# A change to a kernel

A Trainium2 kernel in raw Bass. Each change is traced through the code before it is run; then its result is given, and at the end why.

## The inputs

From the reference program:

~~~python
D_MODEL = 1024
BATCH = 1
SEQ = 512
DEPTH = 1
MEM_LEN = 256
N_ATT_HEADS = 8
ATT_HEAD_DIM = 64
ATT_WIDTH = N_ATT_HEADS * ATT_HEAD_DIM
N_RWKV_HEADS = 8
RWKV_HEAD_DIM = 64
RWKV_WIDTH = N_RWKV_HEADS * RWKV_HEAD_DIM
MIX_WIDTH = ATT_WIDTH + RWKV_WIDTH
MOBA_BLOCK = 256
MOBA_TOP_BLOCKS = 3
MOBA_Q_CHUNK = 16
DECAY_LORA = 64
ICLR_LORA = 64
VRES_LORA = 32
GATE_LORA = 128
RWKV_GN_EPS = 64e-5
N_MEM_HEADS = 4
MEM_HEAD_DIM = D_MODEL // N_MEM_HEADS
N_EXPERTS = 32
N_EXPERT_GROUPS = 8
EXPERTS_PER_GROUP = N_EXPERTS // N_EXPERT_GROUPS
TOP_K = 2
D_EXPERT = 512
MOE_ROW_BLOCK = 128
LN_EPS = 1e-5
RMS_EPS = 1e-6
NEG_INF = -1e30
DEEPNORM_ALPHA = (2 * DEPTH) ** 0.25
DEEPNORM_BETA = (8 * DEPTH) ** -0.25
SHIFT_COLS = 3 * RWKV_WIDTH + DECAY_LORA + ICLR_LORA + GATE_LORA
IN_COLS = 3 * ATT_WIDTH + SHIFT_COLS
RWKV_SPLITS = (RWKV_WIDTH, 2 * RWKV_WIDTH, 3 * RWKV_WIDTH, 3 * RWKV_WIDTH + DECAY_LORA, 3 * RWKV_WIDTH + DECAY_LORA + ICLR_LORA)
~~~

The reference program's inputs, by name, type and shape:

~~~text
x: float32 [1, 512, 1024]
mem: float32 [1, 256, 1024]
w_in: float32 [1, 1024, 3328]
w_in_vres: float32 [0, 1024, 32]
mu_shift: float32 [1, 1792]
mu_vres: float32 [0, 32]
w0: float32 [1, 512]
w_decay_up: float32 [1, 64, 512]
a0: float32 [1, 512]
w_iclr_up: float32 [1, 64, 512]
v0: float32 [0, 512]
w_vres_up: float32 [0, 32, 512]
w_gate_up: float32 [1, 128, 512]
k_k: float32 [1, 512]
k_a: float32 [1, 512]
r_k: float32 [1, 8, 64]
lnx_g: float32 [1, 512]
lnx_b: float32 [1, 512]
attn_out_g: float32 [1, 512]
w_out: float32 [1, 1024, 1024]
w_mem_q: float32 [1, 1024, 1024]
w_mem_kv: float32 [1, 1024, 2048]
w_mem_o: float32 [1, 1024, 1024]
w_router: float32 [1024, 32]
b_router: float32 [32]
w_exp_gate: float32 [1, 32, 1024, 512]
w_exp_up: float32 [1, 32, 1024, 512]
w_exp_down: float32 [1, 32, 512, 1024]
ln_g: float32 [1, 3, 1024]
ln_b: float32 [1, 3, 1024]
~~~

## The kernel

This version passes the check below. Parts that the changes do not touch are left out, as marked.

~~~python
from contextlib import ExitStack
import concourse.bass as bass
from concourse import mybir
ALU = mybir.AluOpType
ACT = mybir.ActivationFunctionType
F32 = mybir.dt.float32
I32 = mybir.dt.int32
U32 = mybir.dt.uint32
AX_X = mybir.AxisListType.X
P = 128
S = 512
D = 1024
KT = D // P
NT = S // P
MEM = 256
MT = MEM // P
# ... lines 17 to 19 left out
NJ = W // P
# ... lines 21 to 24 left out
NE = 32
# ... lines 26 to 29 left out
CAP = 64
WARM = 8
UNREAD = (26, 6, 8)
TOP_K = 2
OFF = 1 << 12
# ... lines 35 to 38 left out
ALPHA = 2.0 ** 0.25
# ... lines 40 to 49 left out
def hybrid_decoder_trunk(nc, x, x_t, mem_t, params, w_in, w_decay_up, w_iclr_up, w_gate_up, w_out, w_mem_q, w_mem_kv, w_mem_o, w_router,
                         b_router, w_exp_gate, w_exp_up, w_exp_down, ln_g, ln_b, out):
    ctx = ExitStack()
    with ctx:
        def sb(name, shape, dt=F32):
            return ctx.enter_context(nc.sbuf_tensor(name, shape, dt))
        def sem(name):
            return ctx.enter_context(nc.semaphore(name))
# ... lines 58 to 63 left out
        def link(eng, ins):
            name, step = {id(nc.vector): ("dve", dve_step), id(nc.scalar): ("act", act_step),
                          id(nc.gpsimd): ("pool", pool_step)}[id(eng)]
            steps[name] += 1
            ins.then_inc(step, 1)
            eng.wait_ge(step, steps[name])
        tpair = ctx.enter_context(nc.psum_tensor("tpair", [P, 2, 512], F32))
        cpair = ctx.enter_context(nc.psum_tensor("cpair", [P, 2, 512], F32))
        bank = ([tpair[:, i, :] for i in range(2)] + [cpair[:, i, :] for i in range(2)]
                + [ctx.enter_context(nc.psum_tensor(f"bank{i}", [P, 512], F32)) for i in range(4, 8)])
        ident = sb("ident", [P, P])
        blkones = sb("blkones", [P, P])
# ... lines 76 to 101 left out
        half = [slice(0, 64), slice(64, 128)]
# ... lines 103 to 123 left out
        def load_group(eng, g, held=None):
# ... lines 125 to 134 left out
                    sem(f"ln{i}_{n}") for n in ("here", "added", "var_done", "rooted", "centred", "shifted"))
# ... lines 136 to 166 left out
        with A:
# ... lines 168 to 181 left out
            with A1:
# ... lines 183 to 205 left out
                AV_EARLY = 3
# ... lines 207 to 220 left out
                    return tile_of(vf, j) if kind == "V" else {"K": kf, "R": rf}[kind][:, j, :]
# ... lines 222 to 419 left out
                                nc.vector.scalar_tensor_tensor(d, chunked(z) if kind == "V" else z, cols[:, i:i + 1], d,
                                                               ALU.mult, ALU.add).then_inc(shifted, 1)
# ... lines 422 to 435 left out
            with A2:
# ... lines 437 to 552 left out
                with nc.Block() as block:
# ... lines 554 to 589 left out
                    def _(pe):
# ... lines 591 to 762 left out
                        def fill(r):
                            for f, part in fill_units[fill_at[r]:fill_at[r + 1]]:
# ... lines 765 to 771 left out
                                dst, cs = fill_bank(f), slice(i * P, (i + 1) * P)
# ... lines 773 to 873 left out
                    def _(act):
                        def copy(dst, src, **kw):
                            return nc.scalar.activation(dst, src, ACT.Copy, **kw)
                        def level_read(n, k):
# ... lines 878 to 882 left out
                            wide = 2 * CH if k < 4 else CH
# ... lines 884 to 935 left out
                        def fill(r):
                            for f in fills_ending(r):
# ... lines 938 to 941 left out
                                src, kw = fill_bank(f)[:, :], {}
                                if kind == "gate":
                                    dst, kw = mixT[:, NJ + i, :], dict(scale=col("lnx_g", i))
                                elif kind == "K":
                                    dst = kmT[:, 2 * i:2 * i + 2, :].rearrange("p a m -> p (a m)")
                                elif kind == "V":
                                    dst = vm[:, i % MT, (i // MT) * 512:(i // MT + 1) * 512]
                                else:
                                    dst = {"AV": av, "AQ": qT, "AK": kT}[kind][:, i, :]
# ... lines 951 to 1187 left out
                        residual(7)
        nc.clear_and_free_semaphores(part_sems)
# ... lines 1190 to 1201 stand in the diff
        lists_at = sb("lists", [P, SLOT // 2])
        ls = Lists(lists_at)
# ... lines 1204 to 1210 stand in the diff
        xgt = sb("xgt", [P, 2, D])
        xg, xrow = xgt[:, 0, :], xgt[:, 1, :].rearrange("p (b c) -> p b c", b=2)
        def slots_of(dve, ls):
            for k in range(TOP_K):
                rows = slice(k * NT, (k + 1) * NT)
# ... lines 1216 to 1218 left out
        def token_columns(pe, ls, blk):
            for k in range(TOP_K):
                pe.wait_ge(hits_done, blk * TOP_K + (k + 1))
                for t in range(NT):
# ... lines 1223 to 1244 stand in the diff
            return [flat[:, 0:HALF], flat[:, HALF:SLOT]]
        places = (halves(ring2[:, 0:SLOT]) + halves(ring2[:, SLOT:2 * SLOT]) + halves(ring2[:, 2 * SLOT:3 * SLOT])
# ... lines 1247 to 1252 left out
        place_in = [sem(f"place_in{i}") for i in range(NPL)]
# ... lines 1254 to 1260 left out
        for n, (e, kind, h) in enumerate(products):
# ... lines 1262 to 1266 left out
        def load_piece(eng, n):
            e, i, h = stream[n]
            eng.dma_start(places[n % NPL], expert_w[i][e][:, h * HALF:(h + 1) * HALF]).then_inc(place_in[n % NPL], 16)
# ... lines 1270 to 1272 left out
        with B:
            def sB(name, shape, dt=F32):
                return B.enter_context(nc.sbuf_tensor(name, shape, dt))
# ... lines 1276 to 1284 left out
            ms_full, ms_max, mp_done, mp_norm = sem("ms_full"), sem("ms_max"), sem("mp_done"), sem("mp_norm")
            mpt_full, mpt_read, mo_full, mo_read = sem("mpt_full"), sem("mpt_read"), sem("mo_full"), sem("mo_read")
# ... lines 1287 to 1300 left out
            pair = sB("pair", [P, NT, NGRP, 6])
            g8 = sB("g8", [P, 3, NT, NGRP])
            t1c = sB("t1c", [P, 4, NT])
# ... lines 1304 to 1310 stand in the diff
            ones = sB("ones", [P, P])
            xs_rows = nc.dram_tensor("xs_rows", (S, D), F32, kind="Internal").ap()
            n2 = Norm(1)
            mo2_full = sem("mo2_full")
            route_consts = sem("route_consts")
            router_here, xs_out = sem("router_here"), sem("xs_out")
            t2_full, t2_act, t2_dve = sem("t2_full"), sem("t2_act"), sem("t2_dve")
            lg_full, lg_read, lt_full, aff_done = sem("lg_full"), sem("lg_read"), sem("lt_full"), sem("aff_done")
            oh_both, gates_done = sem("oh_both"), sem("gates_done")
            oh_done, rk_full, ids_done = sem("oh_done"), sem("rk_full"), sem("ids_done")
            flat = "p a b -> p (a b)"
        PE_LAST = (LAST - 1, LAST)
        extra = sb("extra", [P, HALF])
# ... lines 1324 to 1329 stand in the diff
        hs = sb("hs", [P, DE])
        hb, sil = hs[0:CAP, :], hs[CAP:P, :]
        hT = sb("hT", [P, 2, FT, CAP])
# ... lines 1333 to 1339 stand in the diff
        y_out = [sem(f"y_out{s}") for s in range(2)]
        xgt_full, xgt_read, w_read = sem("xgt_full"), sem("xgt_read"), sem("w_read")
        sil_done, h_done = sem("sil_done"), sem("h_done")
        ht_full, ht_read, y_scaled = sem("ht_full"), sem("ht_read"), sem("y_scaled")
        comb_done, comb_full, comb_read = sem("comb_done"), sem("comb_full"), sem("comb_read")
        y_read, acc_full = [sem(f"y_read{i}") for i in range(NT)], sem("acc_full")
        mean_done, square_done, rows_sum = sem("mean_done"), sem("square_done"), sem("rows_sum")
        out_done = sem("out_done")
        f_end, f_cols, f_x, f_out = sem("f_end"), sem("f_cols"), sem("f_x"), sem("f_out")
# ... lines 1349 to 1356 stand in the diff
        ln3 = free[6].rearrange("p (h d) -> p h d", h=2)
        spare = free[7].rearrange("p (b d) -> p b d", b=2)
        x3 = [yb[t][:, 0, :] for t in range(NT)]
# ... lines 1360 to 1365 stand in the diff
        def down_read(eng, e):
# ... lines 1367 to 1379 stand in the diff
        with nc.Block() as block:
            @block.sync
            def _(sp):
# ... lines 1383 to 1391 left out
                def routing():
# ... lines 1393 to 1403 left out
                    def rows_out(t):
                        sp.wait_ge(n2.shifted, t + 1)
                        sp.dma_start(xs_rows[t * P:(t + 1) * P, :], x1[:, t, :]).then_inc(xs_out, 16)
# ... lines 1407 to 1422 left out
                def experts():
                    sp.wait_ge(asked, 1)
                    load_piece(sp, NPL - 3)
                    sp.wait_ge(xg_here[0], 16)
                    sp.wait_ge(ids_done, 2)
                    sp.wait_ge(gates_done, 1)
                    sp.dma_start(kept_rows[:, :], ls.kept).then_inc(lists_out, 16)
                    sp.wait_ge(tabs_done, 1)
# ... lines 1431 to 1437 left out
                        piece_here(sp, n - 4)
                        load_piece(sp, n)
# ... lines 1440 to 1445 stand in the diff
                            for i in range(3):
                                for h in range(2):
# ... lines 1448 to 1462 stand in the diff
                    sp.wait_ge(out_done, 16 * NT)
                memory()
                routing()
                experts()
            @block.gpsimd
            def _(pool):
# ... lines 1469 to 1480 stand in the diff
                    link(pool, pool.iota(from_last[:, :], pattern=[[-1, NGRP]], base=NGRP, channel_multiplier=0,
                                         allow_small_or_imprecise_dtypes=True))
                    link(pool, pool.iota(ls.thresholds[:, :], pattern=[[CAP, S // CAP - 1]], base=CAP,
                                         channel_multiplier=0, allow_small_or_imprecise_dtypes=True))
                    link(pool, pool.memset(ones[:, :], 1.0))
                    pool.affine_select(out=before[:, :], in_=ones[:, :], compare_op=ALU.is_gt, fill=0.0, base=0,
                                       pattern=[[1, P]], channel_multiplier=-1).then_inc(route_consts, 1)
                    pool.wait_ge(route_consts, 1)
                    pool.wait_ge(lg_full, 2)
                    link(pool, pool.memset(xg[:, :], 0.0))
                    pool.wait_ge(oh_both, 2)
                    wide = [P, TOP_K, NT, NE]
# ... lines 1493 to 1506 stand in the diff
                    limit = pool.alloc_register(name="limit")
                    limits = pool.alloc_register(name="limits")
                    pool.reg_mov(limits, 0)
                    zero_i, one_f = halfp[:, 0:1].bitcast(I32), halfp[:, 1:2]
                    def below(rows):
                        pool.reg_add(limit, limits, rows - 1)
                        return limit
                    def gather(dst, idx):
                        return pool.indirect_dma_start(dst, None, xs_rows[:, :],
# ... lines 1516 to 1561 stand in the diff
            def _(pe):
                def product(h):
# ... lines 1564 to 1643 left out
                def routing():
# ... lines 1645 to 1706 left out
                    pe.wait_ge(ids_done, 1)
                    token_columns(pe, ls, 0)
# ... lines 1709 to 1715 stand in the diff
                        if first:
                            return nc.tensor.matmul(dst, src, ident[rows, rows], start=True, stop=True)
                        return nc.tensor.transpose(dst, src, ident[rows, rows])
# ... lines 1719 to 1753 left out
                    def down(e):
                        pe.wait_ge(ht_read, e + 1)
                        if e and e < LAST:
                            pe.wait_ge(y_scaled, e)
# ... lines 1758 to 1776 left out
                        down(e)
                    def before():
# ... lines 1779 to 1785 stand in the diff
                            turned_tokens(xf, half[0]).then_inc(f_t, 1)
                            pe.wait_ge(f_xt, g)
# ... lines 1788 to 1807 left out
                    hidden(f)
# ... lines 1809 to 1815 stand in the diff
                            for k in range(TOP_K if t == 2 else 1):
                                last = nc.tensor.matmul(bank[acc[t][hf]][:, :], ident[:, :],
                                                        yb[t][:, k, hf * 512:(hf + 1) * 512],
# ... lines 1819 to 1827 left out
                    pe.wait_ge(y_scaled, LAST)
                    combined(0, 0, True)
                    combined(1, 0, True)
                    pe.wait_ge(y_scaled, NE)
# ... lines 1832 to 1842 left out
            def _(act):
# ... lines 1844 to 1886 left out
                def routing():
# ... lines 1888 to 1907 left out
                    nc.scalar.activation(sa[:, 1, 0:NT - 1, :].rearrange("p t e -> p (t e)"),
                                         bank[1][:, 0:(NT - 1) * NE], ACT.Sigmoid).then_inc(aff_done, 1)
# ... lines 1910 to 1912 left out
                def experts():
# ... lines 1914 to 1917 left out
                    def silu(e):
                        gu_read(act, e)
                        nc.scalar.activation(sil, bank[1 + e % 3][0:CAP, :], ACT.Silu).then_inc(sil_done, 1)
                    def first_rows(e):
                        if e >= 2:
# ... lines 1923 to 1931 stand in the diff
                    act.wait_ge(tabs_done, 1)
# ... lines 1933 to 1938 stand in the diff
                            for a in range(2):
                                nc.scalar.activation(combT[:, a, :], bank[6 + a][:, :], ACT.Copy).then_inc(comb_read, 1)
# ... lines 1941 to 1946 stand in the diff
                        with act.Fori(0, NE) as e:
                            g = turn_of(blk, e)
# ... lines 1949 to 1951 left out
                            act.wait_ge(f_cols, g * 4)
                            for h in range(2):
                                nc.scalar.activation(xrow[half[h], 0, :], xf[half[0], h * 512:(h + 1) * 512], ACT.Copy,
                                                     scale=coefc[half[0], :]).then_inc(f_xr, 1)
                            act.wait_ge(f_gu, g)
                            nc.scalar.activation(sil, bank[1][0:CAP, :], ACT.Silu).then_inc(f_sil, 1)
                    more = further_blocks(act, before, body)
                    act.wait_ge(f_end, more * NE + 1)
# ... lines 1960 to 1968 stand in the diff
                    nc.scalar.activation(nmean[:, 0:1], eps[:, :], ACT.Sqrt)
                    unscaled(e)
                    unscaled(f)
                    for t in range(NT):
# ... lines 1973 to 1981 left out
                        nc.scalar.activation(rstd[:, t:t + 1], total[:, t, 2:3], ACT.Sqrt, bias=eps[:, :], scale=1.0 / D)\
                            .then_inc(n3.rooted, 1)
# ... lines 1984 to 1987 left out
            def _(dve):
# ... lines 1989 to 2009 left out
                def routing():
# ... lines 2011 to 2064 left out
                    for k, done in ((2, oh_done), (0, oh_both), (1, oh_both)):
                        V.tensor_tensor(oh[:, k, :, :].rearrange("p t (g i) -> p t g i", i=EPG),
                                        gsel.unsqueeze(3).to_broadcast(g4),
# ... lines 2068 to 2073 stand in the diff
                                              .to_broadcast(wide), ALU.mult))
                    link(dve, V.tensor_reduce(ls.place[:, :], ohr[:, :, :, :].rearrange("p k t e -> p (k t) e"), AX_X,
                                              ALU.add))
                    slots_of(dve, ls)
                    link(dve, V.tensor_tensor(w4[:, :, :, :].rearrange("p k t i -> p k (t i)"),
# ... lines 2079 to 2092 stand in the diff
                                              ALU.add))
                    link(dve, V.tensor_reduce(ls.most_f[:, :], ls.counts[:, :], AX_X, ALU.max))
                    link(dve, V.tensor_scalar(ls.blk_f[:, :], ls.thresholds[:, :], ls.most_f[:, 0:1], None, ALU.is_lt))
                    link(dve, V.tensor_reduce(ls.most_f[:, :], ls.blk_f[:, :], AX_X, ALU.add))
                    link(dve, V.tensor_copy(more_i[:, :], ls.most_f[:, :]))
# ... lines 2098 to 2112 stand in the diff
                    def hidden(e):
                        dve.wait_ge(sil_done, e + 1)
                        V.tensor_tensor(hb, bank[1 + e % 3][CAP:P, :], sil, ALU.mult).then_inc(h_done, 1)
                    def turned(e):
                        dve.wait_ge(ht_full, e + 1)
                        V.tensor_copy(hT[:, e % 2, :, :].rearrange("p k c -> p (k c)"), bank[4][:, 0:FT * CAP])\
                            .then_inc(ht_read, 1)
# ... lines 2120 to 2130 stand in the diff
                        turned(e)
                        out_rows(e)
# ... lines 2133 to 2138 stand in the diff
                    def body(blk):
                        dve.wait_ge(f_end, turn_of(blk, 0))
# ... lines 2141 to 2148 stand in the diff
                            V.tensor_tensor(hb, bank[1][CAP:P, :], sil, ALU.mult).then_inc(f_h, 1)
                            dve.wait_ge(f_ht, g)
# ... lines 2151 to 2153 left out
                            dve.wait_ge(f_cols, g * 4)
# ... lines 2155 to 2157 left out
                    further_blocks(dve, before, body)
                    for e in PE_LAST:
# ... lines 2160 to 2166 stand in the diff
                            dve.wait_ge(rows_sum, t + 1)
                            dve.wait_ge(acc_full, t + 1)
                            for hf in range(2):
                                v = x3[t][:, hf * 512:(hf + 1) * 512]
                                V.scalar_tensor_tensor(v, v, 1.0, bank[acc[t][hf]][:, :], ALU.mult, ALU.add,
                                                       accum_out=total[:, t, hf:hf + 1]).then_inc(n3.added, 1)
                            dve.wait_ge(n3.added, 2 * t + 2)
# ... lines 2174 to 2178 left out
                        if t == 0:
                            dve.wait_ge(n3.here, 32)
                        V.scalar_tensor_tensor(ob[t], x3[t], nmean[:, t:t + 1], ln3[:, 0, :],
                                               ALU.add, ALU.mult).then_inc(n3.centred, 1)
                    def finished(t):
                        dve.wait_ge(n3.rooted, t + 1)
                        link(dve, V.reciprocal(rstd[:, t:t + 1], rstd[:, t:t + 1]))
                        dve.wait_ge(n3.centred, t + 1)
                        V.scalar_tensor_tensor(ob[t], ob[t], rstd[:, t:t + 1], ln3[:, 1, :],
                                               ALU.mult, ALU.add).then_inc(n3.shifted, 1)
# ... lines 2189 to 2223 left out
~~~

## The check

Each version is built for the chip and then run in the instruction-level simulator with its race detector on. The run must end, and the outputs must be finite and agree with the reference within bounds. A version can fail by a data race, a semaphore race, a deadlock, NaN or inf, wrong values, a read of memory that it has not written, or a refusal by the build. The simulator fills memory that was never written with NaN and refuses most reads of bytes that still belong to an earlier tile.

## Change 1, to the kernel above

~~~diff
--- before.py
+++ after.py
@@ -1190,12 +1190,13 @@
         nc.all_engine_barrier()
         ring2 = sb("ring2", [P, 3 * SLOT])
         class Lists:
-            KEPT = 905
+            KEPT = 904
             def __init__(self, flat):
                 self.kept = flat[:, 0:self.KEPT]
                 self.sel_rows = flat[:, 0:768].rearrange("p (k t f e) -> p k t f e", k=TOP_K, t=NT, f=3)
-                self.caps, self.place, self.row_off = flat[:, 768:896], flat[:, 896:904], flat[:, 904:905]
+                self.caps, self.place = flat[:, 768:896], flat[:, 896:904]
                 self.hit = flat[:, 1024:2048].rearrange("p (r c) -> p r c", c=2 * CAP)
+                self.erow = flat[:, 1024:1024 + NE]
                 self.counts, self.thresholds = flat[:, 912:944], flat[:, 944:944 + S // CAP - 1]
                 self.blk_f, self.most_f = flat[:, 952:952 + S // CAP - 1], flat[:, 960:961]
         more_i = sb("more_i", [P, 1], I32)
@@ -1204,7 +1205,8 @@
         stats = lists_at[:, 964:964 + 12 * NT].rearrange("p (t h i) -> p t h i", t=NT, h=2)
         kept_rows = nc.dram_tensor("kept_rows", (P, Lists.KEPT), F32, kind="Internal").ap()
         lists_out, lists_back, asked = sem("lists_out"), sem("lists_back"), sem("asked")
-        tabs = sb("tabs", [P, NE, 4], I32)
+        toks = sb("toks", [P, NE], I32)
+        gates = sb("gates", [P, 2, NE])
         hits_done, tab_full, tabs_done = sem("hits_done"), sem("tab_full"), sem("tabs_done")
         place_down, tokens_known = sem("place_down"), sem("tokens_known")
         xg_here = [sem(f"xg_here{s}") for s in range(2)]
@@ -1223,22 +1225,19 @@
                     last = nc.tensor.matmul(bank[6][0:CAP, 0:NE], ls.hit[:, k * NT + t, 0:CAP], ls.sel_rows[:, k, t, 0, :],
                                             start=(k == 0 and t == 0), stop=(k == TOP_K - 1 and t == NT - 1))
             last.then_inc(tab_full, 1)
-        def row_and_gate_columns(pe, ls):
+        def gate_columns(pe, ls):
             for k in range(TOP_K):
                 for t in range(NT):
                     last = nc.tensor.matmul(bank[7][:, 0:2 * NE], ls.hit[:, k * NT + t, :],
                                             ls.sel_rows[:, k, t, 1:3, :].rearrange("p f e -> p (f e)"),
                                             start=(k == 0 and t == 0), stop=(k == TOP_K - 1 and t == NT - 1))
             last.then_inc(tab_full, 1)
-        def tokens_read(dve, n):
+        def tokens_read(dve, to, n):
             dve.wait_ge(tab_full, 2 * n - 1)
-            nc.vector.tensor_scalar(tabs[0:CAP, :, 0], bank[6][0:CAP, 0:NE], float(OFF), None, ALU.add).then_inc(tokens_known, 1)
-        def rows_and_gates_read(dve, ls, n):
+            nc.vector.tensor_scalar(to[0:CAP, :], bank[6][0:CAP, 0:NE], float(OFF), None, ALU.add).then_inc(tokens_known, 1)
+        def gates_read(dve, to, n):
             dve.wait_ge(tab_full, 2 * n)
-            nc.vector.tensor_scalar(tabs[:, :, 1], bank[7][:, 0:NE], ls.row_off[:, 0:1], None, ALU.add)
-            nc.vector.tensor_scalar(tabs[:, :, 3].bitcast(F32), bank[7][:, 0:NE], 2.0 * S - 2.0 * OFF, ALPHA, ALU.is_lt,
-                                    ALU.mult)
-            nc.vector.tensor_copy(tabs[:, :, 2].bitcast(F32), bank[7][:, NE:2 * NE]).then_inc(tabs_done, 1)
+            nc.vector.tensor_copy(to[:, :, :].rearrange("p f e -> p (f e)"), bank[7][:, 0:2 * NE]).then_inc(tabs_done, 1)
         HALF = SLOT // 2
         LAST = NE - 1
         def halves(flat):
@@ -1304,7 +1303,6 @@
             oh = sB("oh", [P, 3, NT, NE])
             wsel = sB("wsel", [P, 3, NT])
             tokv = sB("tokv", [P, NT])
-            rowv = sB("rowv", [P, TOP_K, NT])
             ohr = pmT[:, 0, 1, 0:TOP_K * NT * NE].rearrange("p (k t e) -> p k t e", k=TOP_K, t=NT)
             from_last = sB("from_last", [P, NGRP])
             before = sB("before", [P, P])
@@ -1324,6 +1322,11 @@
         places += [extra[:, :], lists_at[:, :]]
         halfp, gatec, eps, nmean = blkones[:, 0:2], blkones[:, 2:3], blkones[:, 3:4], blkones[:, 4:4 + NT]
         coefc = blkones[:, 10:11]
+        row_f, row_off, step_i = blkones[:, 11:12], blkones[:, 12:13], blkones[:, 13:14].bitcast(I32)
+        alphac, step_f = blkones[:, 52:53], blkones[:, 53:54]
+        slot_f, blk_of = blkones[:, 28:36], blkones[:, 44:52]
+        slot_at, further_at = blkones[:, 36:44].bitcast(I32), blkones[:, 54:62].bitcast(I32)
+        past = blkones[:, 64:64 + TOP_K * NT * (S // CAP - 1)].rearrange("p (r b) -> p r b", b=S // CAP - 1)
         tokc, rowc = blkones[:, 8:9].bitcast(I32), blkones[:, 9:10].bitcast(I32)
         total = blkones[:, 16:16 + 3 * NT].rearrange("p (t i) -> p t i", t=NT)
         xgT = sb("xgT", [P, KT, CAP])
@@ -1333,7 +1336,10 @@
         ye = sb("ye", [P, 2, DE])
         comb = ye[:, :, :].rearrange("p a (t c) -> p a t c", t=NT)
         combT = sb("combT", [P, 2, S])
-        y_rows = nc.dram_tensor("y_rows", (TOP_K * S * 2, D // 2), F32, kind="Internal").ap()
+        SLOTS, FURTHER = NE * CAP, (S // CAP - 1) * NE * CAP
+        y_first = nc.dram_tensor("y_first", (SLOTS, D), F32, kind="Internal").ap()
+        y_further = nc.dram_tensor("y_further", (FURTHER, D), F32, kind="Internal").ap()
+        y_half_rows = y_further.rearrange("r (h c) -> (r h) c", h=2)
         n3 = Norm(2)
         set_done, late_out = sem("set_done"), sem("late_out")
         x_done, copied = sem("x_done"), sem("copied")
@@ -1349,8 +1355,8 @@
         f_w = [sem(f"f_w{i}") for i in range(3)]
         f_t, f_xt, f_gu, f_sil, f_h = sem("f_t"), sem("f_xt"), sem("f_gu"), sem("f_sil"), sem("f_h")
         f_ht, f_hr, f_y, f_ys, f_xr = sem("f_ht"), sem("f_hr"), sem("f_y"), sem("f_ys"), sem("f_xr")
+        f_rows, f_cleared, f_zero, f_back = sem("f_rows"), sem("f_cleared"), sem("f_zero"), sem("f_back")
         both = (0, 1)
-        y_v = y_rows.rearrange("(k t h) c -> t k (h c)", k=TOP_K, h=2)
         free = [places[n % NPL] for n in range(len(stream) - NPL, len(stream) - 12)]
         yb = [free[t].rearrange("p (k d) -> p k d", k=TOP_K) for t in range(NT)]
         ob = [free[NT + t // 2][:, (t % 2) * D:(t % 2 + 1) * D] for t in range(NT)]
@@ -1360,6 +1366,8 @@
         further_piece = lambda i, h: free[2 * i + h]
         xf = free[6][:, 0:D]
         ls2 = Lists(free[8])
+        toks2 = free[9][:, 0:NE].bitcast(I32).rearrange("p (e i) -> p e i", i=1)
+        gates2 = free[9][:, NE:3 * NE].rearrange("p (f e i) -> p f e i", f=2, i=1)
         acc = ((6, 7), (3, 1), (2, 4), (5, 0))
         def gu_read(eng, e):
             eng.wait_ge(w_read, read_at[e, GU, 1])
@@ -1367,13 +1375,15 @@
             eng.wait_ge(w_read, read_at[e, DN, 1])
         def rows_out(eng):
             for s in range(2):
-                eng.wait_ge(y_out[s], 16 * (LAST - 1) // 2)
-        def further_blocks(eng, before, body):
+                eng.wait_ge(y_out[s], 32 * (LAST - 1) // 2)
+        def further_blocks(eng, before, body, after=None):
             n = eng.value_load(more_i[0:1, 0:1], min_val=0, max_val=S // CAP - 1)
             with eng.If(n > 0):
                 before()
                 with eng.Fori(1, n + 1) as blk:
                     body(blk)
+                if after:
+                    after()
             return n
         def turn_of(blk, e):
             return blk * NE + e - (NE - 1)
@@ -1440,6 +1450,11 @@
                     def before():
                         down_read(sp, LAST - 2)
                         sp.dma_start(ls2.kept, kept_rows[:, :]).then_inc(lists_back, 16)
+                        sp.wait_ge(f_cleared, 1)
+                        for b in range(S // CAP - 1):
+                            sp.dma_start(y_further[b * NE * CAP:(b + 1) * NE * CAP, :].rearrange("(r p) c -> p r c", p=P),
+                                         xf.unsqueeze(1).to_broadcast([P, NE * CAP // P, D])).then_inc(f_zero, 16)
+                        sp.wait_ge(f_zero, 16 * (S // CAP - 1))
                     def body(blk):
                         with sp.Fori(0, NE) as e:
                             sp.wait_ge(f_end, turn_of(blk, e))
@@ -1448,15 +1463,10 @@
                                     sp.dma_start(further_piece(i, h), expert_w[i][e][:, h * HALF:(h + 1) * HALF])\
                                         .then_inc(f_w[i], 16)
                     more = further_blocks(sp, before, body)
-                    rows_out(sp)
-                    sp.wait_ge(late_out, 32)
                     down_read(sp, LAST - 2)
                     sp.wait_ge(f_end, more * NE + 1)
-                    for t in range(NT):
-                        if t == 2:
-                            for h, src in enumerate((ln_g, ln_b)):
-                                sp.dma_start(ln3[:, h, :], src[0, 2:3, :].to_broadcast([P, D])).then_inc(n3.here, 16)
-                        sp.dma_start(yb[t], y_v[t * P:(t + 1) * P, :, :]).then_inc(y_read[t], 16)
+                    for h, src in enumerate((ln_g, ln_b)):
+                        sp.dma_start(ln3[:, h, :], src[0, 2:3, :].to_broadcast([P, D])).then_inc(n3.here, 16)
                     for t in range(NT):
                         sp.wait_ge(n3.shifted, t + 1)
                         sp.dma_start(out[0, t * P:(t + 1) * P, :], ob[t]).then_inc(out_done, 16)
@@ -1469,12 +1479,12 @@
                 def routing():
                     link(pool, pool.iota(tokv[:, :], pattern=[[P, NT]], base=-OFF, channel_multiplier=1,
                                          allow_small_or_imprecise_dtypes=True))
-                    link(pool, pool.iota(rowv[:, :, :], pattern=[[2 * S, TOP_K], [2 * P, NT]], base=-2 * OFF,
-                                         channel_multiplier=2, allow_small_or_imprecise_dtypes=True))
+                    link(pool, pool.iota(ls.erow[:, :], pattern=[[CAP, NE]], base=0, channel_multiplier=0,
+                                         allow_small_or_imprecise_dtypes=True))
+                    link(pool, pool.memset(alphac[:, :], ALPHA))
                     link(pool, pool.iota(ls.caps[:, :], pattern=[[0, 2], [1, CAP]], base=0, channel_multiplier=0,
                                          allow_small_or_imprecise_dtypes=True))
-                    link(pool, pool.memset(ls.row_off[0:CAP, :], 2.0 * OFF))
-                    link(pool, pool.memset(ls.row_off[CAP:P, :], 2.0 * OFF + 1.0))
+                    link(pool, pool.memset(ls.sel_rows[:, 1, :, 2, :], 0.0))
                     link(pool, pool.tensor_tensor(ident4[:, :], ident[:, 0:NE], ident[:, NE:2 * NE], ALU.add))
                     link(pool, pool.tensor_tensor(ident4[:, :], ident4[:, :], ident[:, 2 * NE:3 * NE], ALU.add))
                     link(pool, pool.tensor_tensor(ident4[:, :], ident4[:, :], ident[:, 3 * NE:P], ALU.add))
@@ -1493,14 +1503,14 @@
                     pool.tensor_tensor(ls.sel_rows[:, :, :, 0, :], oh[:, 0:TOP_K, :, :],
                                        tokv[:, :].unsqueeze(1).unsqueeze(3).to_broadcast(wide), ALU.mult)\
                         .then_inc(ids_done, 1)
-                    pool.tensor_tensor(ls.sel_rows[:, :, :, 1, :], oh[:, 0:TOP_K, :, :],
-                                       rowv[:, :, :].unsqueeze(3).to_broadcast(wide), ALU.mult).then_inc(ids_done, 1)
+                    pool.tensor_tensor(ls.sel_rows[:, 0, :, 2, :], oh[:, 0, :, :],
+                                       alphac[:, :].unsqueeze(2).to_broadcast([P, NT, NE]), ALU.mult).then_inc(ids_done, 1)
                     limit = pool.alloc_register(name="first_limit")
                     pool.reg_mov(limit, S - 1)
                     pool.wait_ge(xs_out, 64)
                     pool.wait_ge(tokens_known, 1)
                     pool.indirect_dma_start(xg[half[0], :], None, xs_rows[:, :],
-                                            bass.IndirectOffsetOnAxis(tabs[0:CAP, 0, 0:1].bitcast(U32), 0),
+                                            bass.IndirectOffsetOnAxis(toks[0:CAP, 0:1].bitcast(U32), 0),
                                             bounds_check=limit, oob_is_err=False).then_inc(xg_here[0], 16)
                     pool.tensor_tensor(blkones[:, 15:16], blkones[:, 14:15], blkones[:, 14:15], ALU.add).then_inc(asked, 1)
                 def experts():
@@ -1516,46 +1526,66 @@
                                                        bass.IndirectOffsetOnAxis(idx.bitcast(U32), 0),
                                                        bounds_check=below(S), oob_is_err=False)
                     def scatter(idx, src):
-                        return pool.indirect_dma_start(y_rows[:, :], bass.IndirectOffsetOnAxis(idx.bitcast(U32), 0),
-                                                       src, None, bounds_check=below(TOP_K * S * 2), oob_is_err=False)
+                        return pool.indirect_dma_start(y_half_rows[:, :], bass.IndirectOffsetOnAxis(idx.bitcast(U32), 0),
+                                                       src, None, bounds_check=below(2 * FURTHER), oob_is_err=False)
+                    def collect(dst, src, rows, idx):
+                        return pool.indirect_dma_start(dst, None, src,
+                                                       bass.IndirectOffsetOnAxis(idx.bitcast(U32), 0),
+                                                       bounds_check=below(rows), oob_is_err=False)
                     def rows_in(e):
                         pool.wait_ge(xgt_full, e - 1)
                         pool.wait_ge(x_done, 2 * (e - 1))
-                        gather(xg[half[e % 2], :], tabs[0:CAP, e, 0:1]).then_inc(xg_here[e % 2], 16)
-                    gather(xg[half[1], :], tabs[0:CAP, 1, 0:1]).then_inc(xg_here[1], 16)
+                        gather(xg[half[e % 2], :], toks[0:CAP, e:e + 1]).then_inc(xg_here[e % 2], 16)
+                    gather(xg[half[1], :], toks[0:CAP, 1:2]).then_inc(xg_here[1], 16)
                     pool.wait_ge(tabs_done, 1)
                     pool.memset(eps[:, :], LN_EPS).then_inc(set_done, 1)
                     pool.memset(halfp[:, 0:1], 0.0).then_inc(f_end, 1)
                     pool.memset(halfp[:, 1:2], 1.0).then_inc(set_done, 1)
                     for e in range(LAST - 1):
                         rows_in(e + 2)
-                        pool.wait_ge(y_scaled, e + 1)
-                        scatter(tabs[:, e, 1:2], ye[:, e % 2, :]).then_inc(y_out[e % 2], 16)
                     def before():
                         pool.wait_ge(xgt_full, LAST - 1)
                         pool.wait_ge(set_done, 2)
                         rows_out(pool)
+                        down_read(pool, LAST - 2)
+                        pool.memset(xf, 0.0).then_inc(f_cleared, 1)
+                        pool.wait_ge(f_zero, 16 * (S // CAP - 1))
+                        link(pool, pool.iota(row_f[:, :], pattern=[[0, 1]], base=-2 * CAP, channel_multiplier=2,
+                                             allow_small_or_imprecise_dtypes=True))
+                        link(pool, pool.memset(step_f[:, :], 2.0 * CAP))
+                        link(pool, pool.memset(row_off[0:CAP, :], 0.0))
+                        pool.memset(row_off[CAP:P, :], 1.0 - 2.0 * CAP).then_inc(f_rows, 1)
+                        pool.wait_ge(f_rows, 4)
                     def body(blk):
                         with pool.Fori(0, NE) as e:
                             g = turn_of(blk, e)
                             pool.wait_ge(f_end, g)
                             pool.wait_ge(tabs_done, blk + 1)
-                            pool.tensor_tensor(tokc[0:CAP, :], tabs[0:CAP, e, 0:1], zero_i[0:CAP, :], ALU.add).then_inc(f_cols, 1)
-                            pool.tensor_tensor(rowc[:, :], tabs[:, e, 1:2], zero_i, ALU.add).then_inc(f_cols, 1)
-                            pool.tensor_tensor(gatec[:, :], tabs[:, e, 2:3].bitcast(F32), one_f, ALU.mult)\
-                                .then_inc(f_cols, 1)
-                            pool.tensor_tensor(coefc[:, :], tabs[:, e, 3:4].bitcast(F32), one_f, ALU.mult)\
-                                .then_inc(f_cols, 1)
+                            pool.tensor_tensor(tokc[0:CAP, :], toks2[0:CAP, e, 0:1], zero_i[0:CAP, :], ALU.add).then_inc(f_cols, 1)
+                            pool.tensor_tensor(rowc[:, :], rowc[:, :], step_i, ALU.add).then_inc(f_cols, 1)
+                            pool.tensor_tensor(gatec[:, :], gates2[:, 0, e, 0:1], one_f, ALU.mult).then_inc(f_cols, 1)
+                            pool.tensor_tensor(coefc[:, :], gates2[:, 1, e, 0:1], one_f, ALU.mult).then_inc(f_cols, 1)
                             pool.wait_ge(f_cols, g * 4)
                             gather(xf[half[0], :], tokc[0:CAP, :]).then_inc(f_x, 16)
                             pool.wait_ge(f_ys, g)
                             scatter(rowc[:, :], ye[:, 0, :]).then_inc(f_out, 16)
                             pool.wait_ge(f_out, g * 16)
                             pool.tensor_tensor(gatec[:, :], one_f, one_f, ALU.mult).then_inc(f_end, 1)
-                    further_blocks(pool, before, body)
-                    for e in PE_LAST:
-                        pool.wait_ge(x_done, 2 * (e + 1))
-                        scatter(tabs[:, e, 1:2], xrow[:, e % 2, :]).then_inc(late_out, 16)
+                    def after():
+                        for t in range(NT):
+                            for k in range(TOP_K):
+                                r = k * NT + t
+                                collect(yb[t][:, k, :], y_further[:, :], FURTHER, further_at[:, r:r + 1])\
+                                    .then_inc(f_back, 16)
+                        pool.wait_ge(f_back, 16 * TOP_K * NT)
+                    further_blocks(pool, before, body, after)
+                    rows_out(pool)
+                    pool.wait_ge(late_out, 64)
+                    down_read(pool, LAST - 2)
+                    for t in range(NT):
+                        for k in range(TOP_K):
+                            r = k * NT + t
+                            collect(yb[t][:, k, :], y_first[:, :], SLOTS, slot_at[:, r:r + 1]).then_inc(y_read[t], 16)
                 routing()
                 experts()
             @block.tensor
@@ -1709,7 +1739,7 @@
                     nc.tensor.matmul(bank[5][:, 0:P], ones[:, :], both_k, start=True, stop=True).then_inc(rk_full, 1)
                     pe.wait_ge(ids_done, 2)
                     pe.wait_ge(gates_done, 1)
-                    row_and_gate_columns(pe, ls)
+                    gate_columns(pe, ls)
                     unread(UNREAD[2])
                 def experts():
                     def turn(dst, src, rows, first):
@@ -1779,7 +1809,7 @@
                         pe.wait_ge(y_scaled, LAST - 1)
                     def body(blk):
                         token_columns(pe, ls2, blk)
-                        row_and_gate_columns(pe, ls2)
+                        gate_columns(pe, ls2)
                         with pe.Fori(0, NE) as e:
                             g = turn_of(blk, e)
                             pe.wait_ge(f_x, g * 16)
@@ -1809,7 +1839,7 @@
                     down(f)
                     def rows(t):
                         if t == 2:
-                            pe.wait_ge(y_read[t], 16)
+                            pe.wait_ge(y_read[t], 32)
                         else:
                             pe.wait_ge(rows_sum, t)
                         for hf in range(2):
@@ -1923,9 +1953,19 @@
                             act.wait_ge(y_scaled, e - 1)
                         for h in range(2):
                             nc.scalar.activation(xrow[half[h], e % 2, :], xg[half[e % 2], h * 512:(h + 1) * 512], ACT.Copy,
-                                                 scale=tabs[half[e % 2], e, 3:4].bitcast(F32)).then_inc(x_done, 1)
+                                                 scale=gates[half[e % 2], 1, e:e + 1]).then_inc(x_done, 1)
+                    def result_out(e):
+                        act.wait_ge(y_scaled, e + 1)
+                        for h in range(2):
+                            act.dma_start(y_first[e * CAP:(e + 1) * CAP, h * 512:(h + 1) * 512], ye[half[h], e % 2, :])\
+                                .then_inc(y_out[e % 2], 16)
+                    def token_rows_out(e):
+                        act.wait_ge(x_done, 2 * (e + 1))
+                        for h in range(2):
+                            act.dma_start(y_first[e * CAP:(e + 1) * CAP, h * 512:(h + 1) * 512], xrow[half[h], e % 2, :])\
+                                .then_inc(late_out, 16)
                     def unscaled(e):
-                        act.wait_ge(y_out[e % 2], 16 * (LAST - 1) // 2)
+                        act.wait_ge(y_out[e % 2], 32 * (LAST - 1) // 2)
                         down_read(act, e)
                         nc.scalar.activation(ye[:, e % 2, :], bank[5 if e < LAST else 0][:, :], ACT.Copy)\
                             .then_inc(y_scaled, 1)
@@ -1933,6 +1973,8 @@
                     tokens(0)
                     first_rows(0)
                     for e in range(LAST - 1):
+                        if e:
+                            result_out(e - 1)
                         silu(e)
                         if e == 0:
                             act.wait_ge(comb_full, 1)
@@ -1941,6 +1983,7 @@
                         if e + 1 < LAST - 1:
                             tokens(e + 1)
                             first_rows(e + 1)
+                    result_out(LAST - 2)
                     def before():
                         act.wait_ge(y_scaled, LAST - 1)
                     def body(blk):
@@ -1960,9 +2003,11 @@
                     e, f = PE_LAST
                     tokens(e)
                     first_rows(e)
+                    token_rows_out(e)
                     gu_read(act, e)
                     tokens(f)
                     first_rows(f)
+                    token_rows_out(f)
                     silu(e)
                     silu(f)
                     act.wait_ge(set_done, 1)
@@ -2068,6 +2113,10 @@
                                         oh4[:, k, :, :].unsqueeze(2).to_broadcast(g4), ALU.mult).then_inc(done, 1)
                     wide = [P, TOP_K, NT, NE]
                     dve.wait_ge(oh_both, 2)
+                    link(dve, V.tensor_tensor(ohr[:, :, :, :], oh[:, 0:TOP_K, :, :],
+                                              ls.erow[:, :].unsqueeze(1).unsqueeze(1).to_broadcast(wide), ALU.mult))
+                    link(dve, V.tensor_reduce(slot_f[:, :], ohr[:, :, :, :].rearrange("p k t e -> p (k t) e"), AX_X,
+                                              ALU.add))
                     dve.wait_ge(rk_full, 1)
                     link(dve, V.tensor_tensor(ohr[:, :, :, :], oh[:, 0:TOP_K, :, :],
                                               bank[4][:, 0:P].rearrange("p (t e) -> p t e", t=NT).unsqueeze(1)
@@ -2079,14 +2128,21 @@
                                               oh4[:, 0:TOP_K, :, :].rearrange("p k t i -> p k (t i)"),
                                               sa4[:, 1, :, :].rearrange("p t i -> p (t i)").unsqueeze(1)
                                               .to_broadcast([P, TOP_K, NT * EPG]), ALU.mult))
-                    tokens_read(dve, 1)
+                    rows = TOP_K * NT
+                    link(dve, V.tensor_tensor(past[:, :, :], ls.thresholds[:, :].unsqueeze(1).to_broadcast([P, rows, S // CAP - 1]),
+                                              ls.place[:, :].unsqueeze(2).to_broadcast([P, rows, S // CAP - 1]), ALU.is_le))
+                    link(dve, V.tensor_tensor(slot_f[:, :], slot_f[:, :], ls.place[:, :], ALU.add))
+                    tokens_read(dve, toks, 1)
+                    link(dve, V.tensor_reduce(blk_of[:, :], past[:, :, :], AX_X, ALU.add))
+                    link(dve, V.scalar_tensor_tensor(slot_at[:, :], blk_of[:, :], float(NE * CAP - CAP), slot_f[:, :], ALU.mult,
+                                                     ALU.add))
                     link(dve, V.tensor_reduce(wsel[:, 0:TOP_K, :].rearrange("p k t -> p (k t)"),
                                               w4[:, :, :, :].rearrange("p k t i -> p (k t) i"), AX_X, ALU.add))
                     link(dve, V.tensor_tensor(wsel[:, 2, :], wsel[:, 0, :], wsel[:, 1, :], ALU.add))
                     link(dve, V.reciprocal(wsel[:, 2, :], wsel[:, 2, :]))
                     link(dve, V.tensor_tensor(wsel[:, 0:TOP_K, :], wsel[:, 0:TOP_K, :], wsel[:, 2, :].unsqueeze(1)
                                               .to_broadcast([P, TOP_K, NT]), ALU.mult))
-                    V.tensor_tensor(ls.sel_rows[:, :, :, 2, :], oh[:, 0:TOP_K, :, :],
+                    V.tensor_tensor(ls.sel_rows[:, :, :, 1, :], oh[:, 0:TOP_K, :, :],
                                     wsel[:, 0:TOP_K, :].unsqueeze(3).to_broadcast(wide), ALU.mult).then_inc(gates_done, 1)
                     dve.wait_ge(rk_full, 2)
                     link(dve, V.tensor_reduce(ls.counts[:, :], bank[5][:, 0:P].rearrange("p (t e) -> p e t", t=NT), AX_X,
@@ -2098,15 +2154,15 @@
                     def combination(a):
                         e = PE_LAST[a]
                         for t in range(NT):
-                            link(dve, V.tensor_scalar(comb[:, a, t, :], ls.hit[:, t, :], ls.sel_rows[:, 0, t, 2, e:e + 1], None,
+                            link(dve, V.tensor_scalar(comb[:, a, t, :], ls.hit[:, t, :], ls.sel_rows[:, 0, t, 1, e:e + 1], None,
                                                       ALU.mult))
                             last = V.scalar_tensor_tensor(comb[:, a, t, :], ls.hit[:, NT + t, :],
-                                                          ls.sel_rows[:, 1, t, 2, e:e + 1], comb[:, a, t, :], ALU.mult, ALU.add)
+                                                          ls.sel_rows[:, 1, t, 1, e:e + 1], comb[:, a, t, :], ALU.mult, ALU.add)
                         return last
                     dve.wait_ge(ids_done, 2)
                     dve.wait_ge(gates_done, 1)
                     combination(0)
-                    rows_and_gates_read(dve, ls, 1)
+                    gates_read(dve, gates, 1)
                     combination(1).then_inc(comb_done, 1)
                 def experts():
                     V = nc.vector
@@ -2120,11 +2176,11 @@
                     def out_rows(e):
                         dve.wait_ge(x_done, 2 * (e + 1))
                         if e >= 2:
-                            dve.wait_ge(y_out[e % 2], 16 * (e // 2))
+                            dve.wait_ge(y_out[e % 2], 32 * (e // 2))
                         if e == 0:
                             dve.wait_ge(comb_full, 1)
                         down_read(dve, e)
-                        V.scalar_tensor_tensor(ye[:, e % 2, :], bank[5][:, :], tabs[:, e, 2:3].bitcast(F32), xrow[:, e % 2, :],
+                        V.scalar_tensor_tensor(ye[:, e % 2, :], bank[5][:, :], gates[:, 0, e:e + 1], xrow[:, e % 2, :],
                                                ALU.mult, ALU.add).then_inc(y_scaled, 1)
                     for e in range(LAST - 1):
                         hidden(e)
@@ -2133,6 +2189,14 @@
                     def before():
                         dve.wait_ge(lists_back, 16)
                         rows_out(dve)
+                        dve.wait_ge(f_rows, 1)
+                        V.tensor_scalar(rowc[:, :], row_f[:, :], row_off[:, 0:1], None, ALU.add).then_inc(f_rows, 1)
+                        V.tensor_copy(step_i[:, :], step_f[:, :]).then_inc(f_rows, 1)
+                        link(dve, V.scalar_tensor_tensor(slot_f[:, :], blk_of[:, :], float(NE * CAP - CAP), slot_f[:, :], ALU.mult,
+                                                         ALU.add))
+                        link(dve, V.tensor_scalar(blk_of[:, :], blk_of[:, :], 1.0, float(2 * FURTHER), ALU.is_lt, ALU.mult))
+                        V.scalar_tensor_tensor(further_at[:, :], slot_f[:, :], -float(NE * CAP), blk_of[:, :], ALU.add, ALU.add)\
+                            .then_inc(f_rows, 1)
                         for e in PE_LAST:
                             dve.wait_ge(xg_here[e % 2], 16 * (e // 2 + 1))
                         dve.wait_ge(y_scaled, LAST - 1)
@@ -2141,8 +2205,8 @@
                         V.tensor_scalar(ls2.place[:, :], ls2.place[:, :], -float(CAP), None, ALU.add).then_inc(place_down, 1)
                         dve.wait_ge(place_down, blk)
                         slots_of(dve, ls2)
-                        tokens_read(dve, blk + 1)
-                        rows_and_gates_read(dve, ls2, blk + 1)
+                        tokens_read(dve, toks2[:, :, 0], blk + 1)
+                        gates_read(dve, gates2[:, :, :, 0], blk + 1)
                         with dve.Fori(0, NE) as e:
                             g = turn_of(blk, e)
                             dve.wait_ge(f_sil, g)
@@ -2160,7 +2224,7 @@
                         hidden(e)
                         turned(e)
                     def rows(t):
-                        dve.wait_ge(y_read[t], 16)
+                        dve.wait_ge(y_read[t], 32)
                         V.tensor_tensor(x3[t], yb[t][:, 0, :], yb[t][:, 1, :], ALU.add).then_inc(rows_sum, 1)
                     def summed(t):
                         if t < 2:
~~~

### Trace

1. Hunks in order.
- `Lists`: `KEPT` 905→904, `row_off` removed, `erow` added at columns 1024:1056, inside `hit`.
- `tabs` becomes `toks` and `gates`; the column readers are rewritten.
- `rowv` removed. New views in `blkones`: 11-13, 28:62, 64:120.
- `y_rows` becomes `y_first` and `y_further`. New semaphores `f_rows`, `f_cleared`, `f_zero`, `f_back`.
- `toks2` and `gates2` in `free[9]`; `y_out` counts doubled; `further_blocks` gains `after`.
- sp: zeroes `y_further`, and loads `ln3` earlier.
- pool: new constants, no expert scatter outside the further blocks, `collect` added.
- pe: renamed reader, `y_read` 32.
- act: sends the result rows.
- dve: computes slot indices, prepares `rowc`, uses the new gate columns.

2. Does any `blkones` view overlap another? Old: 0:2, 2, 3, 4:8, 8, 9, 10, 14-15, `total` 16:28. New: 11, 12, 13, 28:36, 36:44, 44:52, 52, 53, 54:62, and 64 + 2·4·7 = 120. All are disjoint and within 128. `alphac` is written early in pool's `routing`, while other engines may still be in `memory`. A reader of whole `blkones` in part B would race; the lines that could hold one are left out. The printed code already wrote column 15 in `routing`, which only weakly suggests that none exists.

3. `erow` shares bytes with `hit`. Pool's iota is linked and precedes `route_consts`. Dve reads it in the first `ohr` product, linked, and `slots_of` writes `hit` later on dve. The wait that puts dve behind pool's constants is left out; dve also needs `from_last` and `thresholds`, issued after `erow`, so a wait covering those covers it. `stats` ends at 1012, clear of 1024.

4. Coefficients: field 1 now holds the gate, from dve under `gates_done`. Field 2 for k=0 is `oh` times `alphac`, under `ids_done` 2; for k=1 it is a linked memset of 0. The broadcast `[P,1,1]` to `[P,4,32]` is legal. Pe waits for `ids_done` 2 and `gates_done` 1 before `gate_columns`; sp waits for the same before storing `kept`. Empty slots get gate 0 and coefficient 0. `combination` reads field 1, the gate, as it should.

5. Slot index by numbers. Thresholds are 64..448. Place 63: no threshold is <= 63, block 0, slot 64e+63. Place 64: block 1, 64e+64+1984 = 64e+2048, the first row of that expert in block 1. Place 130: block 2, 64e+130+3968 = 4096+64e+2. `slot_f` takes e·64 before `ohr` is overwritten, and every step is linked. All values are exact in fp32.

6. `further_at`: block 1, place 64, e=0 gives 2048-2048 = 0. Block 0 gives at least -2048+28672 = 26624, above the limit 14335, so it is skipped. In the final collect, any block ≥1 has slot ≥2048 and is skipped above 2047, keeping the row that `after` fetched. With no further block every index is below 2048, so `yb` is fully written.

7. Is `y_first` fully written before it is read? `result_out` runs for 0..29: at loop turns 1..29 for e-1, then once for 29. `token_rows_out` covers 30 and 31. That is 32·64 = 2048 rows, both column halves. Partitions 0-63 carry columns 0:512 and 64-127 carry 512:1024, as `xrow` is built. Empty slots use finite stale `xg` (memset once) times zero.

8. Counts. `y_out[s]`: 15 experts × 2 × 16 = 480, and 32·30//2 = 480. `out_rows(2)` waits for 32, both halves of expert 0; expert 2 cannot add until its own `y_scaled`, so the count is unambiguous. At e=29 it waits for 448 = 14·32. `late_out` 2·2·16 = 64; `y_read[t]` 32 on dve and on pe; `f_back` and `f_zero` are awaited only as totals.

9. Can act stall dve? At turn e act waits for `y_scaled` e. Dve produces it in `out_rows(e-1)`, needing `silu(e-1)` and `first_rows(e-1)`, both issued on act earlier, and pe's `down(e-1)`, whose printed waits are `ht_read` e and `y_scaled` e-1. No cycle is visible. The lookahead loses some overlap, nothing else.

10. Reuse after the scatter's removal. `rows_in(e+2)` no longer waits for `y_scaled`. Its target `xg[half]` is guarded by `xgt_full` ≥ e'-1 and `x_done` ≥ 2(e'-1), for e'=31: 30 and 60. Both readers, pe and act, are covered. `unscaled` writes `ye` after `y_out` 480. `token_rows_out(30)` reads `xrow` slot 0 while `first_rows(31)` writes slot 1.

11. Further path setup. Pool waits for `rows_out` and `down_read`, clears `xf`, raises `f_cleared`; sp then issues seven DMAs of [128,16,1024] and waits for 112, as does pool. The constants follow. `f_rows`: pool's last memset 1, then dve's three, total 4. Dve waits for 1, and its own increments come after that wait, so only pool's can meet it. Both linked memsets precede it. Act's `result_out(29)` comes before its branch, so `rows_out` can finish.

12. `rowc` start: p<64 gives 2p-128; p≥64 gives 2(p-64)+1-128. Each turn adds 128, so the first turn gives 2p and 2(p-64)+1, half rows of slots 0..63. Turn 33 (block 2, e=0) gives base 4096 = 2·2048. Correct. All operands are int32 on pool, and `f_out` closes each turn before the next write.

13. `after` fills `yb` from `free[0:4]`, which held weight pieces. The last turn waited for `f_out` g·16, behind `f_ys` and thus behind pe's reads. The later collects wait for `f_back` 128. `ln3` lands in `free[6]`, the bytes of `xf`, after `f_end` more·32+1 and `down_read`; with more=0 the last pieces of expert 29 are read.

14. Does `free[9]` exist? `free` has NPL-12 entries, and the full list of `places` is left out. The old code reached `free[8]`, so NPL is at least 21; NPL of 21 would be an index error, 22 is enough. This stays open. If it exists, pieces 170..179 belong to experts 28 and 29, and dve's `y_scaled` 30 covers their reads.

15. Shapes: `toks2[:, :, 0]` and `gates2[:, :, :, 0]` give 2-D and 3-D views that the readers accept. `gates` at `half[e % 2]` matches the partitions of `xg`. `tabs`, 512 bytes, becomes 384, and `rowv` goes, so space shrinks.

16. Weighing: no printed line yields a fault. The riskiest access is the final indirect read of `y_first`, closed by `rows_out(pool)` and `pool.wait_ge(late_out, 64)`. Remaining doubt lies in the length of `free` and hidden readers of `blkones`. The forecast is a pass.

Verdict before the run: it passes the check (chance of passing: 79 in 100).

### Result

The version deadlocked.

~~~text
DeadlockException: Deadlock detected!
simulate(): machine quiescent with 23 timeline(s) still parked — deadlock:
  Core 0: DVE waits for an instruction of its own.
  The program has branches, so an instruction said to be still to come may never run.
  Core 0: DVE is stuck at I-8566 (EventSemaphore, just before kernel.py:2251): dve_step (Sem100
~~~

## Trying a fix

The message says that DVE waits on `dve_step` (cut before its counts), just before kernel.py:2251, and that branches exist. By the hunk offsets, 2251 is the last `scalar_tensor_tensor` of `finished`, so the stuck wait is that of the linked `reciprocal`. `link` adds one to `steps["dve"]` while the code is written out, whether or not the instruction ever runs. Change 1 put two `link(dve, ...)` calls, on `slot_f` and `blk_of`, into `before()`, which runs only under `eng.If(n > 0)`. With n = 0 they never run, so the next wait asks for two increments too many. The repair must keep branch work off `dve_step`; `f_rows` is used only in the branch, so counts 4 and 5 order the two steps and pool waits for 6. Pool's links in its own `before()` precede no later printed pool link and cause no such wait.

~~~diff
--- before.py
+++ after.py
@@ -1556,5 +1556,5 @@
                         link(pool, pool.memset(row_off[0:CAP, :], 0.0))
                         pool.memset(row_off[CAP:P, :], 1.0 - 2.0 * CAP).then_inc(f_rows, 1)
-                        pool.wait_ge(f_rows, 4)
+                        pool.wait_ge(f_rows, 6)
                     def body(blk):
                         with pool.Fori(0, NE) as e:
@@ -2193,7 +2193,10 @@
                         V.tensor_scalar(rowc[:, :], row_f[:, :], row_off[:, 0:1], None, ALU.add).then_inc(f_rows, 1)
                         V.tensor_copy(step_i[:, :], step_f[:, :]).then_inc(f_rows, 1)
-                        link(dve, V.scalar_tensor_tensor(slot_f[:, :], blk_of[:, :], float(NE * CAP - CAP), slot_f[:, :], ALU.mult,
-                                                         ALU.add))
-                        link(dve, V.tensor_scalar(blk_of[:, :], blk_of[:, :], 1.0, float(2 * FURTHER), ALU.is_lt, ALU.mult))
+                        V.scalar_tensor_tensor(slot_f[:, :], blk_of[:, :], float(NE * CAP - CAP), slot_f[:, :], ALU.mult,
+                                               ALU.add).then_inc(f_rows, 1)
+                        dve.wait_ge(f_rows, 4)
+                        V.tensor_scalar(blk_of[:, :], blk_of[:, :], 1.0, float(2 * FURTHER), ALU.is_lt, ALU.mult)\
+                            .then_inc(f_rows, 1)
+                        dve.wait_ge(f_rows, 5)
                         V.scalar_tensor_tensor(further_at[:, :], slot_f[:, :], -float(NE * CAP), blk_of[:, :], ALU.add, ALU.add)\
                             .then_inc(f_rows, 1)
~~~

With the branch skipped, `dve_step` now receives every increment that `finished` waits for. With it taken, `f_rows` gets one from pool and five from dve; the waits for 4 and 5 count everything issued before them, and later increments follow those waits, so no count is ambiguous. Pool waits for all six. Nothing changes in space. The remaining risk is a fault in the last norm or the output values that the deadlock hid; a pass is likely. Chance of passing: 86 in 100.

The patched version passed the check.

The run confirms that moving the two dve links to `f_rows` ends the deadlock, with no second fault in this check; the patched version was not run on a chip. It does not show that the branch was taken, so the counts 4, 5 and 6 rest on the code. The patch cures the fault and keeps the whole change. Pool's three links in its `before()` deserve the same mending, should a pool link ever follow the branch.

## Why change 1 failed

A link is safe only where each run that reaches a later link of the same engine has also run the earlier ones, because the awaited total is fixed while the code is written out. Before the change, dve's printed `before()` held waits and no link, so skipping it cost no count. A chip would hang too: the Trainium skill's debugging page names unsatisfiable semaphore waits as a cause of hangs (not run).

The trace in hindsight. Step 11 is where it went wrong. It examined the setup in `before()` only for a taken branch, counted `f_rows` to 4, and said "Both linked memsets precede it". Step 5's "every step is linked" is true and harmless, since those links stand in `routing`, outside the branch. Step 16's "no printed line yields a fault" is false, because the two dve links in `before()` and the body of `link` are printed. It was assumed that `link` is neutral wherever it stands.

Step 13 even considered more=0, but only for the bytes of `ln3`; following dve past the skipped branch to the reciprocal in `finished` would have shown the shortfall.

Step 14 gave pieces 170..179 as a fact, though they hold only for an NPL of 22 and a stream of 192. Its doubt about whether `free[9]` exists is settled by the patched version, which keeps it and passes.

To carry over. When an edit adds a call that counts semaphore steps at build time inside a run-time branch, follow the same engine with the branch skipped and compare its next wait on that semaphore with the increments that really run.
